# A change to a kernel

A Trainium2 kernel in Tile for eight cores. Each change is traced through the code before it is run; then its result is given, and at the end why.

## The inputs

From the reference program:

~~~python
D_MODEL = 1024
BATCH = 1
SEQ = 512
DEPTH = 2
CHUNK = 64
Q_BLOCK = 128
MEM_LEN = 256
BRANCH_D = D_MODEL // 2
N_BRANCH = 3
CONV_D = BRANCH_D
CONV_K = 31
DIFF_HEADS = 4
DIFF_DH = D_MODEL // 16
DIFF_VD = 2 * DIFF_DH
DIFF_D = DIFF_HEADS * DIFF_VD
GMLP_D = BRANCH_D
GMLP_GROUPS = 4
GMLP_GD = GMLP_D // GMLP_GROUPS
GMLP_CHUNK = 128
N_REL_BUCKETS = 32
REL_MAX_DIST = 128
XATTN_HEADS = 4
XATTN_DH = D_MODEL // 8
XATTN_D = XATTN_HEADS * XATTN_DH
D_FF = 2816
FFN_K = 3
EPS = 1e-6
NEG_INF = -1e30
COL_A = 2 * CONV_D
COL_QK = DIFF_HEADS * 2 * DIFF_DH
COL_V = DIFF_D
COL_C = 2 * GMLP_D
COL_G = N_BRANCH * D_MODEL
IN_COLS = COL_A + 2 * COL_QK + COL_V + COL_C + COL_G
SPLITS = (COL_A, COL_A + COL_QK, COL_A + 2 * COL_QK, COL_A + 2 * COL_QK + COL_V, COL_A + 2 * COL_QK + COL_V + COL_C)
kernel_name = 'hybrid_chunk_causal_encoder'
~~~

## The kernel

This version passes the check below. Parts that the changes do not touch are left out, as marked.

~~~python
import math
from contextlib import ExitStack
import numpy as np
import ml_dtypes
from concourse import mybir
import concourse.bass as bass
BF = mybir.dt.bfloat16
F32 = mybir.dt.float32
FH = mybir.dt.float16
AF = mybir.ActivationFunctionType
ALU = mybir.AluOpType
AX = mybir.AxisListType
G = [list(range(8))]
DEPTH = 2
EPS = 1e-6
DEBUG = None
def input_shard_spec():
    A = ("core_a", "core_b", "hbm")
    return {
        "x": (None, A, None),
        "w_xkv": (None, None, A),
        "w_down": (None, A, None),
        "rel_bias": (None, ("core_a", "core_b")),
        "conv_w": (None, None, A),
        "conv_b": (None, A),
    }
def _bucket(rel):
    n = np.abs(rel)
    lr = np.log(np.maximum(n, 1).astype(np.float32) / np.float32(8)).astype(np.float32) / np.float32(math.log(16))
    large = np.minimum(8 + (lr * np.float32(8)).astype(np.int32), 15)
    return np.where(rel > 0, 16, 0) + np.where(n < 8, n, large)
def kernel(tc, ins, outs):
    nc = tc.nc
    bf = ml_dtypes.bfloat16
    pid = nc.partition_id()
    oh = np.zeros((128, 640), np.float32)
    rel = np.arange(-511, 128)
# ... lines 38 to 41 left out
    cA_d = nc.inline_tensor(np.concatenate([eye, eye[::-1], id2, cmb], 1).astype(bf), name="c_a")
    oh_d = nc.inline_tensor(oh[0:32].astype(bf), name="c_b")
    cm = np.zeros((8, 128, 66), np.float32)
    for r in range(8):
        cm[r, :, 0:64] = (np.arange(128)[:, None] <= 64 * (r % 2) + np.arange(64)[None, :])
        cm[r, :, 64 + r // 4] = 1.0
    cm_d = nc.inline_tensor(cm.astype(bf), name="c_dyn")
    wvec_d = nc.dram_tensor("wvec_scratch", [1, 640], BF)
    dbg_n = [0]
    def dbg(name, ap):
        if DEBUG is None:
            return
        shape = list(ap.shape)
        t = nc.dram_tensor("dbg_" + name, shape, ap.dtype)
        DEBUG.append("dbg_" + name)
        nc.sync.dma_start(out=t[tuple(slice(None) for _ in shape)], in_=ap)
    with (
        tc.manual_schedule(engines={mybir.EngineType.SP, mybir.EngineType.Pool, mybir.EngineType.PE, mybir.EngineType.DVE, mybir.EngineType.Activation}),
        tc.sbuf_pool(name="const", bufs=1) as cp,
        tc.sbuf_pool(name="wts", bufs=1) as wp,
        tc.sbuf_pool(name="act", bufs=1) as ap_,
        tc.sbuf_pool(name="tmp", bufs=2) as tp,
        tc.psum_pool(name="pmm", bufs=5) as pm,
        tc.psum_pool(name="ptr", bufs=2) as pt,
        tc.psum_pool(name="po", bufs=1) as po,
    ):
        ld = nc.sync
        def mm_tile(shape=(128, 512)):
            return pm.tile(list(shape), F32, name="mm")
        def tr_tile(shape=(128, 512), dt=FH):
            return pt.tile(list(shape), dt, name="tr")
        def bcast_load(eng, tile_ap, src_ap, n):
            eng.dma_start(out=tile_ap, in_=src_ap.unsqueeze(0).to_broadcast([n] + list(src_ap.shape)))
        xb = cp.tile([128, 512], BF, name="xb")
        nc.sync.dma_start(out=xb[0:64, :], in_=ins["x"][0][:, 0:512])
        nc.sync.dma_start(out=xb[64:128, :], in_=ins["x"][0][:, 512:1024])
        mhalf = cp.tile([128, 4], F32, name="mhalf")
        nc.gpsimd.memset(mhalf[:], -0.5)
        warm = cp.tile([128, 1], F32, name="warm")
        nc.scalar.activation(out=warm[:], in_=mhalf[:, 0:1], func=AF.Exp)
        cA = cp.tile([128, 448], BF, name="cA")
        nc.sync.dma_start(out=cA[:], in_=cA_d[:, :])
        ident, flip, id2 = cA[:, 0:128], cA[:, 128:256], cA[:, 256:320]
        def gb_load(src, nm, eng):
            t = cp.tile([128, 2, 512], BF, name=nm)
            for h in range(2):
                bcast_load(eng, t[64 * h:64 * h + 64, :, :], src[:, 512 * h:512 * h + 512], 64)
            return t
        G_mix = gb_load(ins["norm_mix_g"], "G_mix", nc.sync)
        tab = cp.tile([32, 1], BF, name="tab")
        nc.sync.dma_start(out=tab[:], in_=ins["rel_bias"][:, :])
        onehot = ap_.tile([32, 640], BF, name="onehot", tag="gs")
        nc.sync.dma_start(out=onehot[:], in_=oh_d[:, :])
        W = {}
        def kview(ap):
            return ap.rearrange("(k p) f -> p k f", p=128)
        def load_win_a(l):
            w = ins["w_in"][l]
            wqk = wp.tile([128, 8, 128], BF, name="wqk")
            ld.dma_start(out=wqk[:, :, 0:64], in_=kview(w[:, bass.ds(1024 + pid * 64, 64)]))
            ld.dma_start(out=wqk[:, :, 64:128], in_=kview(w[:, bass.ds(1536 + pid * 64, 64)]))
            W["wqk"] = wqk
        def load_wa(l):
            w = ins["w_in"][l]
            wa = wp.tile([128, 8, 128], BF, name="wa")
            ld.dma_start(out=wa[:, :, 0:64], in_=kview(w[:, bass.ds(pid * 64, 64)]))
            ld.dma_start(out=wa[:, :, 64:128], in_=kview(w[:, bass.ds(512 + pid * 64, 64)]))
            W["wa"] = wa
        def load_wv(l):
            w = ins["w_in"][l]
            wv = wp.tile([128, 8, 128], BF, name="wv")
            ld.dma_start(out=wv[:], in_=kview(w[:, bass.ds(2048 + (pid // 2) * 128, 128)]))
            W["wv"] = wv
        def load_wg(l, which=(2, 0, 1)):
            w = ins["w_in"][l]
            if which[0] == 2:
                wg_ = wp.tile([128, 3, 8, 128], BF, name="wg")
                W["wg"] = wg_
            for i in which:
                ld.dma_start(out=W["wg"][:, i, :, :], in_=kview(w[:, bass.ds(3584 + 1024 * i + pid * 128, 128)]))
        def load_wc(l, which=(0, 1, 2, 3)):
            w = ins["w_in"][l]
            if which[0] == 0:
                wc_ = wp.tile([128, 8, 1024], BF, name="wc", tag="wc")
                W["wc"] = wc_
            for q in which:
                ld.dma_start(out=W["wc"][:, 2 * q:2 * q + 2, :], in_=kview(w[256 * q:256 * q + 256, 2560:3584]))
        def load_br(l, which=(2, 0, 1)):
            if which[0] == 2:
                wbr_ = wp.tile([128, 3, 4, 1024], BF, name="wbr", tag="wbr")
                W["br"] = wbr_
            wbr = W["br"]
            for i in which:
                for q in range(2):
                    ld.dma_start(out=wbr[:, i, 2 * q:2 * q + 2, :], in_=kview(ins["w_br"][l, i][256 * q:256 * q + 256, :]))
        def load_out(l):
            wout = wp.tile([128, 8, 1024], BF, name="wout")
            for q in range(4):
                ld.dma_start(out=wout[:, 2 * q:2 * q + 2, :], in_=kview(ins["w_out"][l][256 * q:256 * q + 256, :]))
            W["out"] = wout
        def load_x(l):
            wxx = wp.tile([128, 8192], BF, name="wxx", tag="wc")
            wxq = wxx[:, 0:4096].rearrange("p (k f) -> p k f", k=8)
            wxo = wxx[:, 4096:8192].rearrange("p (k f) -> p k f", k=4)
            for q in range(2):
                ld.dma_start(out=wxq[:, 4 * q:4 * q + 4, :], in_=kview(ins["w_xq"][l][512 * q:512 * q + 512, :]))
            for q in range(2):
                ld.dma_start(out=wxo[:, 2 * q:2 * q + 2, :], in_=kview(ins["w_xo"][l][256 * q:256 * q + 256, :]))
            W["x"] = (wxq, wxo)
        def load_ffn(l):
            wff = wp.tile([128, 8704], BF, name="wff", tag="wbr")
            wup = wff[:, 0:5632].rearrange("p (k f) -> p k f", k=8)
            wdn = wff[:, 5632:8704].rearrange("p (k f) -> p k f", k=3)
            for gq in range(2):
                for q in range(2):
                    ld.dma_start(out=wup[:, 4 * q:4 * q + 4, 352 * gq:352 * gq + 352],
                                 in_=kview(ins["w_up"][l][512 * q:512 * q + 512, bass.ds(2816 * gq + pid * 352, 352)]))
            ld.dma_start(out=wdn[:, 0:2, :], in_=kview(ins["w_down"][l][0:256, :]))
            ld.dma_start(out=wdn[:96, 2, :], in_=ins["w_down"][l][256:352, :])
            W["ffn"] = (wup, wdn)
        scr = cp.tile([1, 8], FH, name="scr")
        def hold(ap):
            nc.sync.dma_start(out=scr[:], in_=ap)
        identh = cp.tile([128, 128], FH, name="identh")
        identf = cp.tile([128, 128], F32, name="identf")
        nc.vector.tensor_copy(out=identf[:], in_=ident)
        nc.vector.tensor_copy(out=identh[:], in_=ident)
        cmbt = cp.tile([128, 128], F32, name="cmbt")
        nc.vector.tensor_copy(out=cmbt[:], in_=cA[:, 320:448])
        id2h = cp.tile([128, 64], F32, name="id2h")
        nc.vector.tensor_scalar(out=id2h[:], in0=id2, scalar1=0.5, scalar2=None, op0=ALU.mult)
        glu = ap_.tile([128, 544], FH, name="glu")
        nc.gpsimd.memset(glu[:], 0.0)
        ones = cp.tile([1, 128], BF, name="ones")
        nc.gpsimd.memset(ones[:], 1.0)
        def rstd_of(src, p, n, scale, eps):
            v = tp.tile([128, 4], F32, name="rv")
            nc.vector.tensor_scalar(out=v[:p, :n], in0=src, scalar1=scale, scalar2=eps, op0=ALU.mult, op1=ALU.add)
            r = tp.tile([128, 4], F32, name="rr")
            nc.gpsimd.tensor_tensor(out=r[:p, :n], in0=v[:p, :n], in1=mhalf[:p, :n], op=ALU.pow)
            return r
        X = ap_.tile([128, 512], F32, name="X")
        nc.vector.tensor_copy(out=X[:], in_=xb[:])
        HV = (slice(0, 256), slice(256, 512))
        def upd_gain(gt, upd=None):
            ss = tp.tile([128, 2], F32, name="ss")
            h = tp.tile([128, 512], F32, name="hx", bufs=1)
            for i, q in enumerate(HV):
                if upd is not None:
                    upd(i, q)
                junk = tp.tile([128, 256], FH, name="junk")
                nc.scalar.activation(out=junk[:], in_=X[:, q], func=AF.Square, accum_out=ss[:, i:i + 1])
                nc.vector.tensor_tensor(out=h[:, q], in0=X[:, q], in1=gt[:, q], op=ALU.mult)
            return h, ss
        def add_from(pss, c):
            def upd(i, q):
                nc.vector.scalar_tensor_tensor(out=X[:, q], in0=pss[i][:, 0:256], scalar=c, in1=X[:, q], op0=ALU.mult, op1=ALU.add)
            return upd
        def fill(n):
            if n > 0:
                ps = po.tile([128, 512], F32, name="fill_ps", tag="o_ps")
                for _ in range(n):
                    nc.tensor.matmul(ps[:], lhsT=ident, rhs=xb[:], start=True, stop=True)
        def sumsq_rows(ss):
            ps = mm_tile()
            for i in range(2):
                nc.tensor.matmul(ps[:, 0:1], lhsT=cmbt[:], rhs=ss[:, i:i + 1], start=(i == 0), stop=(i == 1))
            return ps
        def transp_f(h, mid=None):
            trs = []
            for q in range(2):
                if q == 1 and mid is not None:
                    mid()
                trf = pt.tile([128, 256], F32, name="tr")
                for j in range(2):
                    nc.tensor.transpose(trf[:, 128 * j:128 * j + 128], h[:, 256 * q + 128 * j:256 * q + 128 * j + 128], identf[:])
                trs.append(trf)
            return trs
        def transp_and_rstd(h, ss):
            res = []
            trf = transp_f(h, lambda: res.append(sumsq_rows(ss)))
            return trf, rstd_of(res[0][:, 0:1], 128, 1, 1.0 / 1024, EPS)
        def norm_T(gt, nm, upd=None, mid=None):
            h, ss = upd_gain(gt, upd)
            if upd is not None:
                fill(2)
            trf, r = transp_and_rstd(h, ss)
            if mid is not None:
                mid()
            else:
                fill(2)
            rb = mm_tile()
            nc.tensor.matmul(rb[:, 0:64], lhsT=r[:, 0:1].to_broadcast([128, 128]), rhs=id2h[:], start=True, stop=True)
            if mid is None:
                fill(2)
            rbs = tp.tile([128, 64], F32, name="rbs")
            nc.scalar.copy(out=rbs[:], in_=rb[:, 0:64])
            hs = ap_.tile([128, 512], FH, name=nm)
            for q in range(2):
                nc.vector.tensor_tensor(out=hs[:, 256 * q:256 * q + 256].rearrange("p (m t) -> p m t", m=4),
                                        in0=trf[q][:].rearrange("p (m t) -> p m t", m=4),
                                        in1=rbs[:].unsqueeze(1).to_broadcast([128, 4, 64]), op=ALU.mult)
            return hs
        def kt_of(m):
            return 4 * (m % 2) + m // 2
        def allgather(dst, src, pat="R p f -> S p R f"):
            with tc.collective(replica_groups=G, shared_outs=[dst], sems=1) as cc:
                inc = cc.remote_dma_broadcast_einops(dst, src, remote_sem=cc.sems[0], repeat=pat)
                cc.wait_inc(cc.sems[0], inc, acquire=[dst])
        def ag_T(cg, dst, src):
            sv = src[:].rearrange("p (m f) -> p m f", m=8)
            incs = [cg.remote_dma_broadcast_einops(dst[:, 4 * q:4 * q + 4, :], sv[:, 4 * q:4 * q + 4, :], remote_sem=cg.sems[q],
                                                   repeat="R p m f -> S p m (R f)") for q in range(2)]
            for q in range(2):
                cg.wait_inc(cg.sems[q], incs[q], acquire=[dst[:, 4 * q:4 * q + 4, :]])
        def allgather_T(dst, src):
            with tc.collective(replica_groups=G, shared_outs=[dst[:]], sems=2) as cg:
                ag_T(cg, dst, src)
        def alltoall(dst, src, pat="R p S f -> S p R f"):
            with tc.collective(replica_groups=G, shared_outs=[dst], sems=1) as cc:
                inc = cc.remote_dma_broadcast_einops(dst, src, remote_sem=cc.sems[0], rearrange=pat)
                cc.wait_inc(cc.sems[0], inc, acquire=[dst])
        load_win_a(0)
        load_wa(0)
        dynt = cp.tile([128, 66], BF, name="dynt")
        nc.gpsimd.dma_start(out=dynt[:], in_=cm_d[bass.ds(pid, 1)].rearrange("o p c -> (o p) c"))
        cbt = cp.tile([1, 2, 64], BF, name="cbt")
        nc.gpsimd.dma_start(out=cbt[:], in_=ins["conv_b"][:, :].unsqueeze(0))
        gbr = cp.tile([6, 128], BF, name="gbr")
        nc.gpsimd.dma_start(out=gbr[:], in_=ins["gate_b"][:, :, bass.ds(pid * 128, 128)].rearrange("l a b -> (l a) b"))
        wl = cp.tile([32, 128], BF, name="wl")
        nc.gpsimd.memset(wl[:], 0.0)
        for l in range(DEPTH):
            nc.sync.dma_start(out=wl[16 * l:16 * l + 15, :], in_=ins["conv_w"][l][0:30, :].rearrange("(a b) c -> a (b c)", b=2))
            nc.sync.dma_start(out=wl[16 * l + 15:16 * l + 16, 0:64], in_=ins["conv_w"][l][30:31, :])
        Bt = cp.tile([128, 512], BF, name="Bt")
        wvec = ap_.tile([1, 640], BF, name="wvec", tag="act2")
        wv_pss = []
        def bias_mm():
            wv_ps, wv_ps2 = mm_tile(), mm_tile()
            nc.tensor.matmul(wv_ps[0:1, :], lhsT=tab[:, 0:1], rhs=onehot[:, 0:512], start=True, stop=True)
            nc.tensor.matmul(wv_ps2[0:1, 0:128], lhsT=tab[:, 0:1], rhs=onehot[:, 512:640], start=True, stop=True)
            wv_pss.extend((wv_ps, wv_ps2))
        hT = ap_.tile([128, 8, 512], FH, name="hT1", tag="hT")
        with tc.collective(replica_groups=G, shared_outs=[hT[:]], sems=2) as cg:
            hs = norm_T(G_mix[:, 0, :], "hs1", mid=bias_mm)
            fill(5)
            hold(hs[0:1, 0:8])
            ag_T(cg, hT, hs)
        nc.scalar.copy(out=wvec[:, 0:512], in_=wv_pss[0][0:1, :])
        nc.scalar.copy(out=wvec[:, 512:640], in_=wv_pss[1][0:1, 0:128])
        nc.scalar.dma_start(out=wvec_d[:, :], in_=wvec[:])
        nc.scalar.dma_start(out=Bt[:], in_=bass.AP(wvec_d, 0, [[1, 128], [1, 512]]))
        load_wv(0)
        nc.gpsimd.memset(Bt[64:128, 448:512], -1e30)
        load_wc(0)
        def row_load(nm, p):
            t = cp.tile([p, 2, 512], BF, name=nm + "_t")
            bcast_load(nc.sync, t[:], ins[nm][:, :], p)
            return t
        P_glg, P_glb = row_load("gmlp_ln_g", 128), row_load("gmlp_ln_b", 128)
        load_wg(0, (2,))
        wsl = ap_.tile([64, 8, 128], BF, name="wsl", tag="h2")
        nc.sync.dma_start(out=wsl[:], in_=ins["w_s"][:, :, bass.ds((pid % 2) * 64, 64), :].rearrange("l g t s -> t (l g) s"))
        bsl = cp.tile([1, 8, 64], BF, name="bsl")
        nc.sync.dma_start(out=bsl[:], in_=ins["b_s"][:, :, bass.ds((pid % 2) * 64, 64)].rearrange("l g t -> (l g) t").unsqueeze(0))
        lamt = ap_.tile([64, 4, 2, 64], BF, name="lamt", tag="hs3")
        for i, nm in enumerate(("lam_q1", "lam_q2", "lam_k1", "lam_k2")):
            bcast_load(nc.sync, lamt[:, i, :, :], ins[nm][:, :], 64)
        sgr = cp.tile([2, 128], BF, name="sgr")
        nc.sync.dma_start(out=sgr[:], in_=ins["subln_g"][:, :])
        load_wg(0, (0, 1))
        clr = cp.tile([16, 128], BF, name="clr")
        nc.sync.dma_start(out=clr[0:8, :], in_=ins["conv_ln_g"][:, :].rearrange("l (k p) -> (l k) p", p=128))
        nc.sync.dma_start(out=clr[8:16, :], in_=ins["conv_ln_b"][:, :].rearrange("l (k p) -> (l k) p", p=128))
        M = {}
        def load_mem():
            M["mgr"] = cp.tile([128, 2, 8], BF, name="mgr")
            nc.sync.dma_start(out=M["mgr"][:], in_=ins["norm_mem_g"][:, :].rearrange("l (p k) -> p l k", k=8))
            memr_ = ap_.tile([128, 2, 1024], BF, name="memr", tag="dR")
            M["memr"] = memr_[:]
            m0 = ap_.tile([128, 4096], BF, name="mem0", tag="kvR0")
            m1 = ap_.tile([128, 4096], BF, name="mem1", tag="kvR1")
            wkv1 = cp.tile([128, 8, 128], BF, name="wkv1")
# ... lines 326 to 328 left out
            M["lo"] = [m[:, 3072:4096].rearrange("p (k f) -> p k f", k=8) for m in (m0, m1)]
            nc.sync.dma_start(out=M["memr"], in_=ins["mem"][0].rearrange("(a p) f -> p a f", p=128))
            for l in range(DEPTH):
                nc.sync.dma_start(out=M["wkv"][l], in_=ins["w_xkv"][l].rearrange("(p k) f -> p k f", k=8))
        mg = cp.tile([128, 16], F32, name="mg")
        mr = cp.tile([128, 2], F32, name="mr")
        mss = cp.tile([128, 2], F32, name="mss")
        def mem_sq():
            memr = M["memr"]
            mjunk = tp.tile([128, 1024], BF, name="mjunk", bufs=1, tag="mC")
            for a in range(2):
                nc.scalar.activation(out=mjunk[:], in_=memr[:, a, :], func=AF.Square, accum_out=mss[:, a:a + 1])
        def mem_T():
            memr = M["memr"]
            nc.vector.tensor_copy(out=mg[:], in_=M["mgr"][:].rearrange("p l k -> p (l k)"))
            mrr = rstd_of(mss[:], 128, 2, 1.0 / 1024, EPS)
            for q in range(2):
                tr = pt.tile([128, 1024], BF, name="tr")
                for i in range(4):
                    for a in range(2):
                        nc.tensor.transpose(tr[:, 256 * i + 128 * a:256 * i + 128 * a + 128], memr[:, a, 4 * q + i::8], ident)
                nc.vector.tensor_copy(out=M["T"][:, 4 * q:4 * q + 4, :].rearrange("p k t -> p (k t)"), in_=tr[:])
            nc.vector.tensor_copy(out=mr[:], in_=mrr[:, 0:2])
        kvs = ap_.tile([128, 2, 512], FH, name="kvs")
        selt = cp.tile([128, 2], F32, name="selt")
        def mem_w(l):
            for k in range(8):
                nc.scalar.activation(out=M["hi"][l][:, k, :], in_=M["wkv"][l][:, k, :], func=AF.Copy, scale=mg[:, 8 * l + k:8 * l + k + 1])
                nc.vector.scalar_tensor_tensor(out=M["lo"][l][:, k, :], in0=M["wkv"][l][:, k, :], scalar=mg[:, 8 * l + k:8 * l + k + 1],
                                               in1=M["hi"][l][:, k, :], op0=ALU.mult, op1=ALU.subtract)
        def mem_kv_mm(l):
            pkv = mm_tile()
            for a in range(2):
                for hl, gw in enumerate((M["hi"][l], M["lo"][l])):
                    for k in range(8):
                        nc.tensor.matmul(pkv[:, 128 * a:128 * a + 128], lhsT=M["T"][:, k, 128 * a:128 * a + 128], rhs=gw[:, k, :],
                                         start=(hl + k == 0), stop=(hl + k == 8))
            tok = tp.tile([128, 256], F32, name="tok", tag="zT", bufs=1)
            for a in range(2):
                nc.vector.tensor_scalar(out=tok[:, 128 * a:128 * a + 128], in0=pkv[:, 128 * a:128 * a + 128], scalar1=mr[:, a:a + 1], scalar2=None, op0=ALU.mult)
            return tok
        def mem_kv_fin(l, tok):
            trk = pt.tile([128, 256], F32, name="tr")
            for a in range(2):
                nc.tensor.transpose(trk[:, 128 * a:128 * a + 128], tok[:, 128 * a:128 * a + 128], identf[:])
            nc.vector.tensor_scalar(out=tok[:], in0=tok[:], scalar1=selt[:, 1:2], scalar2=None, op0=ALU.mult)
            tk2 = tp.tile([128, 256], F32, name="tk2", tag="thT", bufs=1)
            nc.vector.scalar_tensor_tensor(out=tk2[:], in0=trk[:], scalar=selt[:, 0:1], in1=tok[:], op0=ALU.mult, op1=ALU.add)
            nc.vector.tensor_copy(out=kvs[:, l, 0:256], in_=tk2[:])
            nc.vector.tensor_tensor(out=kvs[:, l, 256:512], in0=tk2[:], in1=kvs[:, l, 0:256], op=ALU.subtract)
        wcol = cp.tile([128, 32], BF, name="wcol")
        def setup_wcol():
            tr = tr_tile(dt=BF)
            nc.tensor.transpose(tr[:, 0:32], wl[:], ident[0:32, 0:32])
            nc.vector.tensor_scalar(out=wcol[:], in0=tr[:, 0:32], scalar1=0.5, scalar2=None, op0=ALU.mult)
        diag = []
        def make_diag(l):
            d = cp.tile([128, 16, 64], BF, name=f"diag{l}")
            nc.gpsimd.tensor_tensor(out=d[:], in0=id2.unsqueeze(1).to_broadcast([128, 16, 64]),
                                    in1=wcol[:, 16 * l:16 * l + 16].unsqueeze(2).to_broadcast([128, 16, 64]), op=ALU.mult)
            diag.append(d)
        gbias = cp.tile([128, 6], F32, name="gbias")
        def setup_gbias():
            tr = tr_tile(dt=BF)
            nc.tensor.transpose(tr[:, 0:6], gbr[:], ident[0:6, 0:6])
            nc.vector.tensor_scalar(out=gbias[:], in0=tr[:, 0:6], scalar1=0.5, scalar2=None, op0=ALU.mult)
        wsT, fc = [], None
        g_x = [None] * DEPTH
        def setup_ws():
            for l in range(DEPTH):
                tr = tr_tile(dt=BF)
                for g in range(4):
                    nc.tensor.transpose(tr[:, 64 * g:64 * g + 64], wsl[:, 4 * l + g, :], ident[0:64, 0:64])
                t = cp.tile([128, 4, 64], BF, name=f"wsT{l}")
                nc.vector.tensor_tensor(out=t[:], in0=tr[:, 0:256].rearrange("p (g t) -> p g t", g=4),
                                        in1=dynt[:, 0:64].unsqueeze(1).to_broadcast([128, 4, 64]), op=ALU.mult)
                wsT.append(t)
        neglam = cp.tile([64, 2], F32, name="neglam")
        subg = cp.tile([128, 2], F32, name="subg")
        clc = cp.tile([128, 16], F32, name="clc")
        def setup_lam():
            lp = ap_.tile([64, 4, 64], F32, name="lp", tag="xPT")
            nc.vector.tensor_tensor(out=lp[:].rearrange("p (a b) c -> p a b c", a=2), in0=lamt[:, 0:2, :, :], in1=lamt[:, 2:4, :, :], op=ALU.mult)
            ls = cp.tile([64, 4], F32, name="ls")
            nc.vector.tensor_reduce(out=ls[:], in_=lp[:], axis=AX.X, op=ALU.add)
            le = cp.tile([64, 4], F32, name="le")
            nc.scalar.activation(out=le[:], in_=ls[:], func=AF.Exp)
            nc.vector.tensor_tensor(out=neglam[:], in0=le[:, 2:4], in1=le[:, 0:2], op=ALU.subtract)
            for l in range(DEPTH):
                nc.vector.tensor_scalar(out=neglam[:, l:l + 1], in0=neglam[:, l:l + 1], scalar1=-(0.8 - 0.6 * math.exp(-0.3 * l)), scalar2=None, op0=ALU.add)
        def setup_cols():
            tr = tr_tile(dt=BF)
            nc.tensor.transpose(tr[:, 0:2], sgr[:], ident[0:2, 0:2])
            nc.tensor.transpose(tr[:, 2:18], clr[:], ident[0:16, 0:16])
            for l in range(DEPTH):
                li = 0.8 - 0.6 * math.exp(-0.3 * l)
                nc.vector.tensor_scalar(out=subg[:, l:l + 1], in0=tr[:, l:l + 1], scalar1=2.0 * (1.0 - li), scalar2=None, op0=ALU.mult)
            nc.vector.tensor_copy(out=clc[:], in_=tr[:, 2:18])
        def load_fc():
            fcr = ap_.tile([4, 2, 2, 352], BF, name="fcr", tag="dR")
            for gq in range(2):
                nc.sync.dma_start(out=fcr[0:3, :, gq, :], in_=ins["ffn_conv_w"][:, :, bass.ds(2816 * gq + pid * 352, 352)].rearrange("l t c -> t l c"))
                nc.sync.dma_start(out=fcr[3:4, :, gq, :], in_=ins["ffn_conv_b"][:, bass.ds(2816 * gq + pid * 352, 352)].unsqueeze(0))
            return fcr
        def setup_fc(fcr):
            fc = cp.tile([128, 6, 8], F32, name="fc")
# ... lines 435 to 447 left out
        def gelu_stages(ps, out, shape):
            p, n = shape
            sq = tp.tile([128, 512], F32, name="gsq", tag="fy0")
            arg = tp.tile([128, 512], F32, name="garg", tag="fy1")
            th = tp.tile([128, 512], F32, name="gth", tag="fth")
# ... lines 453 to 461 left out
        def gelu2(ps, out, shape):
            for _ in gelu_stages(ps, out, shape):
                pass
        kv_sent = False
        for l in range(DEPTH):
            wqk, wa, wv = W["wqk"], W["wa"], W["wv"]
            wg, wc = W["wg"], W["wc"]
            cR = ap_.tile([64, 8, 64], FH, name="cR")
            oR = ap_.tile([64, 8, 128], F32, name="oR")
            gR = ap_.tile([128, 3, 8, 64], FH, name="gR")
            wcol_stack = ExitStack()
            cc = wcol_stack.enter_context(tc.collective(replica_groups=G, shared_outs=[cR[:], oR[:], gR[:]], sems=5))
            def exch(k, dst, src):
                inc = cc.remote_dma_broadcast_einops(dst, src, remote_sem=cc.sems[k], rearrange="R p S f -> S p R f")
                cc.wait_inc(cc.sems[k], inc, acquire=[dst])
            def u_mm():
                u_ps = mm_tile((128, 512))
                for g in range(4):
                    for m in range(8):
                        nc.tensor.matmul(u_ps[:, 64 * g:64 * g + 64], lhsT=wc[:, kt_of(m), 128 * g:128 * g + 128], rhs=hs[:, 64 * m:64 * m + 64],
                                         start=(m == 0), stop=(m == 7))
                return u_ps
            def u_part():
                u_ps = u_mm()
                u2 = ap_.tile([128, 256], F32, name="u2")
                gelu2(u_ps[:, 0:256], u2[:], (128, 256))
                return u2
            def v_mm():
                v_ps = mm_tile()
                for m in range(8):
                    nc.tensor.matmul(v_ps[:], lhsT=hT[:, m, bass.ds((pid // 2) * 128, 128)], rhs=wc[:, kt_of(m), 512:1024], start=(m == 0), stop=(m == 7))
                return v_ps
            def v_gelu(v_ps):
                v2 = tp.tile([128, 512], F32, name="v2", bufs=1)
                gelu2(v_ps[:], v2[:], (128, 512))
                return v2
            def v_norm(v2):
                st = tp.tile([128, 6], F32, name="bst")
                nc.vector.bn_stats(out=st[:], in_=v2[:])
                mv = tp.tile([128, 2], F32, name="bmv")
                nc.vector.bn_aggr(out=mv[:], in_=st[:])
                r = rstd_of(mv[:, 1:2], 128, 1, 1.0, 4 * EPS)
                vh = tp.tile([128, 512], F32, name="vh", bufs=1)
                nc.vector.scalar_tensor_tensor(out=vh[:], in0=v2[:], scalar=mv[:, 0:1], in1=P_glg[:, l, :], op0=ALU.subtract, op1=ALU.mult)
                vn = tp.tile([128, 512], FH, name="vn", bufs=1)
                nc.vector.scalar_tensor_tensor(out=vn[:], in0=vh[:], scalar=r[:, 0:1], in1=P_glb[:, l, :], op0=ALU.mult, op1=ALU.add)
                return vn
# ... lines 509 to 514 left out
            qT = ap_.tile([64, 512], FH, name="qT")
            kT = ap_.tile([64, 512], FH, name="kT")
# ... lines 517 to 525 left out
            tb = tp.tile([64, 512], F32, name="tb", bufs=1)
            nc.scalar.activation(out=tb[:], in_=ps[64:128, :], func=AF.Tanh, scale=0.5)
            sm = tp.tile([128, 4], F32, name="psum_")
            prs, spss = {}, {}
            def score(i):
                n = 128 * (i + 1)
                s_ps = mm_tile()
                nc.tensor.matmul(s_ps[:, 0:n], lhsT=flip, rhs=Bt[:, 384 - 128 * i:512], start=True, stop=False)
                nc.tensor.matmul(s_ps[:, 0:n], lhsT=qT[:, 128 * i:128 * i + 128], rhs=kT[:, 0:n], start=False, stop=True)
                spss[i] = s_ps
            def soft(i):
                n = 128 * (i + 1)
                s_ps = spss[i]
                nm = tp.tile([128, 1], F32, name="nmax")
                nc.vector.tensor_reduce(out=nm[:], in_=s_ps[:, 0:n], axis=AX.X, op=ALU.max, negate=True)
                pr = tp.tile([128, n], FH, name=f"prob{i}", bufs=1)
                nc.scalar.activation(out=pr[:], in_=s_ps[:, 0:n], func=AF.Exp, bias=nm[:], accum_out=sm[:, i:i + 1])
                prs[i] = pr
            def glu_part():
                nc.vector.scalar_tensor_tensor(out=glu[0:64, 30:542], in0=tb[:], scalar=1.0, in1=ps[0:64, :], op0=ALU.add, op1=ALU.mult)
                nc.vector.tensor_copy(out=glu[64:128, 29:541], in_=glu[0:64, 30:542])
# ... lines 547 to 557 left out
            ri = tp.tile([128, 4], F32, name="rinv")
            nc.vector.reciprocal(out=ri[:], in_=sm[:])
            if l > 0:
                v2 = v_gelu(v_ps)
            psv = mm_tile()
            for t in range(4):
                for m in range(8):
                    nc.tensor.matmul(psv[:, 128 * t:128 * t + 128], lhsT=hT[:, m, 128 * t:128 * t + 128], rhs=wv[:, kt_of(m), :],
                                     start=(m == 0), stop=(m == 7))
            V = ap_.tile([128, 4, 128], FH, name="V")
            nc.scalar.copy(out=V[:].rearrange("p a b -> p (a b)"), in_=psv[:])
            if l == 0:
                v_ps = v_mm()
            PTs = {}
            def ptr(i):
                n = 128 * (i + 1)
                tr = tr_tile()
                for j in range(i + 1):
                    nc.tensor.transpose(tr[:, 128 * j:128 * j + 128], prs[i][:, 128 * j:128 * j + 128], identh[:])
                PTi = ap_.tile([128, i + 1, 128], FH, name=f"PT{i}")
                nc.vector.tensor_copy(out=PTi[:, 0:i + 1, :].rearrange("p a b -> p (a b)"), in_=tr[:, 0:n])
                PTs[i] = PTi
            c_ps = mm_tile()
            def conv(b):
                nc.tensor.matmul(c_ps[:, 64 * b:64 * b + 64], lhsT=ones[:], rhs=cbt[:, l, :], start=True, stop=False)
                for i in range(16):
                    nc.tensor.matmul(c_ps[:, 64 * b:64 * b + 64], lhsT=glu[:, 128 * b + 2 * i:128 * b + 2 * i + 128], rhs=diag[l][:, i, :],
                                     start=False, stop=(i == 15))
# ... lines 586 to 592 left out
            o_ps = po.tile([128, 4, 128], F32, name="o_ps")
# ... lines 594 to 596 left out
            o_s = ap_.tile([64, 4, 2, 128], F32, name="o_s", tag="xPT32")
            for hh in range(2):
                nc.vector.tensor_tensor(out=o_s[:, :, hh, :], in0=o_ps[64 * hh:64 * hh + 64, :, :],
                                        in1=ri[64 * hh:64 * hh + 64, :].unsqueeze(2).to_broadcast([64, 4, 128]), op=ALU.mult)
            exch(1, oR[:], o_s[:].rearrange("p i h v -> p (i h) v"))
            conv(3)
            c_s = ap_.tile([64, 4, 2, 64], FH, name="c_s")
            for hh in range(2):
                nc.scalar.copy(out=c_s[:, :, hh, :], in_=c_ps[64 * hh:64 * hh + 64, 0:256].rearrange("p (b c) -> p b c", b=4))
            exch(0, cR[:], c_s[:].rearrange("p b h c -> p (b h) c"))
            if l == 0:
                load_mem()
                load_br(0, (2, 1))
                v2 = tp.tile([128, 512], F32, name="v2", bufs=1)
                u2 = ap_.tile([128, 256], F32, name="u2")
# ... lines 612 to 621 left out
                next(su_)
            else:
                vn = v_norm(v2)
            gs = ap_.tile([128, 3, 8, 64], FH, name="gs")
            def gate(i):
                ps = mm_tile()
                for m in range(8):
                    nc.tensor.matmul(ps[:], lhsT=wg[:, i, kt_of(m), :], rhs=hT[:, m, :], start=(m == 0), stop=(m == 7))
                nc.scalar.activation(out=gs[:, i, :, :].rearrange("p s t -> p (s t)"), in_=ps[:], func=AF.Tanh, scale=0.5,
                                     bias=gbias[:, 3 * l + i:3 * l + i + 1])
                exch(2 + i, gR[:, i, :, :], gs[:, i, :, :])
            def sv_part():
                sv_ps = mm_tile()
                for g in range(4):
                    nc.tensor.matmul(sv_ps[:, 64 * g:64 * g + 64], lhsT=ones[:], rhs=bsl[:, 4 * l + g, :], start=True, stop=False)
                    nc.tensor.matmul(sv_ps[:, 64 * g:64 * g + 64], lhsT=vn[:, 128 * g:128 * g + 128], rhs=wsT[l][:, g, :], start=False, stop=True)
                ycT = ap_.tile([128, 4, 64], FH, name="ycT")
                nc.vector.tensor_tensor(out=ycT[:].rearrange("p a b -> p (a b)"), in0=sv_ps[:, 0:256], in1=u2[:], op=ALU.mult)
                dbg(f"yc{l}", ycT[:])
                return ycT
            gate(2)
            if l == 0:
                vn = v_norm(v2)
                nc.vector.tensor_copy(out=selt[:], in_=dynt[:, 64:66])
                gate(0)
                setup_ws()
                setup_lam()
                setup_cols()
                mem_sq()
                gate(1)
                hold(gs[0:1, 1, 0, 0:8])
                load_br(0, (0,))
                load_out(0)
                G_x = gb_load(ins["norm_xattn_g"], "G_x", nc.sync)
                load_x(0)
                fcr = load_fc()
                G_f = gb_load(ins["norm_ffn_g"], "G_f", nc.sync)
                g_fin = cp.tile([128, 512], BF, name="g_fin")
                for h in range(2):
                    bcast_load(nc.sync, g_fin[64 * h:64 * h + 64, :], ins["norm_final_g"][512 * h:512 * h + 512], 64)
            od = tp.tile([64, 4, 128], F32, name="od", bufs=1)
            o4 = oR[:].rearrange("p (h m) v -> p h m v", m=2)
            nc.vector.scalar_tensor_tensor(out=od[:], in0=o4[:, :, 1, :], scalar=neglam[:, l:l + 1], in1=o4[:, :, 0, :], op0=ALU.mult, op1=ALU.add)
            oss = tp.tile([64, 4], F32, name="oss")
            ojk = tp.tile([64, 128], FH, name="ojk", bufs=1)
# ... lines 667 to 669 left out
            st = tp.tile([64, 6], F32, name="bst2")
            nc.vector.bn_stats(out=st[:], in_=cRf)
            mv = tp.tile([64, 2], F32, name="bmv2")
            nc.vector.bn_aggr(out=mv[:], in_=st[:])
            rc = rstd_of(mv[:, 1:2], 64, 1, 1.0, EPS)
            ro = rstd_of(oss[:], 64, 4, 1.0 / 128, EPS)
            if l > 0:
                gate(0)
            ycT = sv_part()
            za = tp.tile([64, 512], F32, name="za", bufs=1)
            nc.vector.tensor_scalar(out=za[:], in0=cRf, scalar1=mv[:, 0:1], scalar2=rc[:64, 0:1], op0=ALU.subtract, op1=ALU.mult)
            rdg = tp.tile([64, 4, 64], F32, name="rdg", bufs=1)
            nc.vector.tensor_tensor(out=rdg[:], in0=identf[0:64, 0:64].unsqueeze(1).to_broadcast([64, 4, 64]),
                                    in1=ro[:64, 0:4].unsqueeze(2).to_broadcast([64, 4, 64]), op=ALU.mult)
            if l == 0:
                mem_T()
                mem_w(0)
                tok = mem_kv_mm(0)
                make_diag(1)
                mem_kv_fin(0, tok)
            else:
                gate(1)
            wbr, wout = W["br"], W["out"]
            def br(i, yT):
                b_ps = mm_tile()
                for f in range(8):
                    for k in range(4):
                        nc.tensor.matmul(b_ps[:, 64 * f:64 * f + 64], lhsT=wbr[:, i, k, 128 * f:128 * f + 128], rhs=yT[:, k, :],
                                         start=(k == 0), stop=(k == 3))
                return b_ps
            def gmul(out, i, b_ps, q):
                nc.vector.scalar_tensor_tensor(out=out[:, q], in0=gR[:, i, :, :].rearrange("p r t -> p (r t)")[:, q], scalar=1.0,
                                               in1=b_ps[:, q], op0=ALU.add, op1=ALU.mult)
            ALL = slice(0, 512)
            trz = pt.tile([128, 256], F32, name="tr")
            for k in range(4):
                nc.tensor.transpose(trz[:, 64 * k:64 * k + 64], za[:, 128 * k:128 * k + 128], identf[0:64, 0:64])
            zT = tp.tile([128, 4, 64], F32, name="zT", bufs=1)
            thT = tp.tile([128, 4, 64], F32, name="thT", bufs=1)
            nc.vector.tensor_tensor(out=zT[:], in0=trz[:].rearrange("p (k t) -> p k t", k=4),
                                    in1=clc[:, 4 * l:4 * l + 4].unsqueeze(2).to_broadcast([128, 4, 64]), op=ALU.mult)
            nc.vector.tensor_tensor(out=zT[:], in0=zT[:], in1=clc[:, 8 + 4 * l:12 + 4 * l].unsqueeze(2).to_broadcast([128, 4, 64]), op=ALU.add)
            nc.scalar.activation(out=thT[:], in_=zT[:], func=AF.Tanh, scale=0.5)
            tr = pt.tile([128, 256], F32, name="tr")
            for k in range(4):
                nc.tensor.matmul(tr[:, 64 * k:64 * k + 64], lhsT=od[:, k, :], rhs=rdg[:, k, :], start=True, stop=True)
            bC = br(2, ycT)
            ybT = ap_.tile([128, 4, 64], FH, name="ybT")
            nc.scalar.activation(out=ybT[:].rearrange("p a b -> p (a b)"), in_=tr[:], func=AF.Identity, scale=subg[:, l:l + 1])
            yaT = ap_.tile([128, 4, 64], FH, name="yaT")
# ... lines 720 to 722 left out
            mC = tp.tile([128, 512], F32, name="mC", bufs=1)
            gmul(mC, 2, bC, ALL)
            mA = tp.tile([128, 512], F32, name="mA", bufs=1, tag="vh")
            mB = tp.tile([128, 512], F32, name="mB", bufs=1, tag="v2")
            order = (1, 0) if l == 0 else (0, 1)
            b1 = br(order[0], (yaT, ybT)[order[0]])
            gmul(mA, order[0], b1, ALL)
            nc.vector.tensor_tensor(out=mC[:], in0=mC[:], in1=mA[:], op=ALU.add)
            b2 = br(order[1], (yaT, ybT)[order[1]])
            mT = ap_.tile([128, 8, 64], FH, name="mT")
# ... lines 733 to 736 left out
            fill(3)
            w_pss = [mm_tile(), mm_tile()]
            for f0 in (0, 4):
                for q in range(2):
# ... lines 741 to 746 left out
            kvR = ap_.tile([128, 8, 512], FH, name=f"kvR{l}")
# ... lines 748 to 762 left out
            h2 = ap_.tile([128, 2, 512], FH, name="h2")
            for i, q in enumerate(HV):
                nc.scalar.copy(out=h2[:, 0, q], in_=trf[i][:])
                nc.vector.tensor_tensor(out=h2[:, 1, q], in0=trf[i][:], in1=h2[:, 0, q], op=ALU.subtract)
            rs = tp.tile([128, 1], F32, name="xrs")
            nc.vector.tensor_scalar(out=rs[:], in0=r[:, 0:1], scalar1=128 ** -0.5, scalar2=None, op0=ALU.mult)
            q_ps = mm_tile()
            for g in range(4):
                for hl in range(2):
# ... lines 772 to 775 left out
            xq = ap_.tile([128, 2, 4, 64], FH, name="xq")
# ... lines 777 to 779 left out
            nm = tp.tile([128, 2], F32, name="xnm")
            xp = tp.tile([128, 2, 256], FH, name="xp", bufs=1)
            sm = tp.tile([128, 2], F32, name="xsm")
            ri = tp.tile([128, 2], F32, name="xri")
            xPT = ap_.tile([128, 4, 128], FH, name="xPT")
# ... lines 785 to 811 left out
            xoT = ap_.tile([128, 4, 64], FH, name="xoT")
# ... lines 813 to 832 left out
            hF = ap_.tile([128, 8, 512], FH, name="hT2", tag="hT")
# ... lines 834 to 841 left out
            def conv_taps(ps, y, f, t0, t1, base):
                p = f.shape[0]
                nc.scalar.activation(out=y[:p, t0:t1], in_=ps[:p, t0 - base:t1 - base], func=AF.Identity, scale=f[:, 4 * l + 2:4 * l + 3],
                                     bias=f[:, 4 * l + 3:4 * l + 4])
                for d in (1, 2):
                    lo = max(t0, d)
                    nc.vector.scalar_tensor_tensor(out=y[:p, lo:t1], in0=ps[:p, lo - d - base:t1 - d - base], scalar=f[:, 4 * l + 2 - d:4 * l + 3 - d],
                                                   in1=y[:p, lo:t1], op0=ALU.mult, op1=ALU.add)
            def silu(p, y, th):
                nc.vector.scalar_tensor_tensor(out=y[:p, :], in0=th[:p, :], scalar=1.0, in1=y[:p, :], op0=ALU.add, op1=ALU.mult)
            for j in range(3):
                p = 128 if j < 2 else 96
                a = ap_.tile([128, 512], FH, name=f"act{j}")
                ys = []
                for gq in range(2):
                    c0 = 352 * gq + 128 * j
                    f = fc[:p, 3 * gq + j, :]
                    y = tp.tile([128, 512], F32, name=f"fy{gq}")
# ... lines 860 to 868 left out
                    if gq == 0:
                        th = tp.tile([128, 512], F32, name="fth")
# ... lines 871 to 879 left out
            ds_ = ap_.tile([128, 8, 512], FH, name="ds_", tag="hT")
            dR = ap_.tile([128, 8, 512], FH, name="dR")
# ... lines 882 to 910 left out
            def upd_ffn(i, q):
                ps = mm_tile()
                for R in range(8):
                    nc.tensor.matmul(ps[:, 0:256], lhsT=identh[:], rhs=dR[:, R, q], start=(R == 0), stop=(R == 7))
                nc.vector.scalar_tensor_tensor(out=X[:, q], in0=ps[:, 0:256], scalar=0.5, in1=X[:, q], op0=ALU.mult, op1=ALU.add)
            if l + 1 < DEPTH:
                hs = norm_T(G_mix[:, l + 1, :], "hs1", upd_ffn)
                dbg(f"xffn{l}", X[:])
                hT = ap_.tile([128, 8, 512], FH, name="hT1", tag="hT")
# ... lines 920 to 926 left out
        hfin = tp.tile([128, 512], BF, name="hfin", bufs=1)
        nc.vector.tensor_scalar(out=hfin[:, 0:256], in0=h[:, 0:256], scalar1=r[:, 0:1], scalar2=None, op0=ALU.mult)
        nc.scalar.activation(out=hfin[:, 256:512], in_=h[:, 256:512], func=AF.Copy, scale=r[:, 0:1])
        fin = ap_.tile([128, 8, 512], BF, name="hT2", tag="hT")
# ... lines 931 to 940 left out
~~~

## The check

Each version is built for the chip and then run in the instruction-level simulator with its race detector on. The run must end, and the outputs must be finite and agree with the reference within bounds. A version can fail by a data race, a semaphore race, a deadlock, NaN or inf, wrong values, a read of memory that it has not written, or a refusal by the build. The simulator fills memory that was never written with NaN and refuses most reads of bytes that still belong to an earlier tile. Tile gives a tile its slot at its first write; tiles of one tag take their slots in the order in which the code first writes them, while other ready work may be reordered; a deadlock over slots is found when the kernel is built. The race detector takes semaphore waits and drains, with what follows from them, as order. Queue order serves between TensorE's matmuls and transposes, except in the row-tile case below; on another engine it does not order a compute instruction's write after an earlier compute instruction's read, whatever the distance. It also counts as data races, when nothing orders them, two engines on one PSUM bank and 32-partition quadrant, reads included; two matmuls from different row tiles of one tiling mode into one bank and quadrant; and two Pool instructions in which different Q7 cores both read or both write the same 16 partitions, the cores being counted from each operand's start partition. A wait on an engine's compute instruction covers its earlier compute instructions. Most reads of SBUF or PSUM bytes last written under another tensor's name are refused, padding included.

## Change 1, to the kernel above

~~~diff
--- before.py
+++ after.py
@@ -72,6 +72,10 @@
             return pt.tile(list(shape), dt, name="tr")
         def bcast_load(eng, tile_ap, src_ap, n):
             eng.dma_start(out=tile_ap, in_=src_ap.unsqueeze(0).to_broadcast([n] + list(src_ap.shape)))
+        tab = cp.tile([32, 1], BF, name="tab")
+        nc.scalar.dma_start(out=tab[:], in_=ins["rel_bias"][:, :])
+        onehot = ap_.tile([32, 640], BF, name="onehot", tag="gs")
+        nc.scalar.dma_start(out=onehot[:], in_=oh_d[:, :])
         xb = cp.tile([128, 512], BF, name="xb")
         nc.sync.dma_start(out=xb[0:64, :], in_=ins["x"][0][:, 0:512])
         nc.sync.dma_start(out=xb[64:128, :], in_=ins["x"][0][:, 512:1024])
@@ -87,11 +91,14 @@
             for h in range(2):
                 bcast_load(eng, t[64 * h:64 * h + 64, :, :], src[:, 512 * h:512 * h + 512], 64)
             return t
+        Bt = cp.tile([128, 512], BF, name="Bt")
+        wvec = ap_.tile([1, 640], BF, name="wvec", tag="act2")
+        wv_ps, wv_ps2 = mm_tile(), mm_tile()
+        nc.tensor.matmul(wv_ps[0:1, :], lhsT=tab[:, 0:1], rhs=onehot[:, 0:512], start=True, stop=True)
+        nc.tensor.matmul(wv_ps2[0:1, 0:128], lhsT=tab[:, 0:1], rhs=onehot[:, 512:640], start=True, stop=True)
+        nc.scalar.copy(out=wvec[:, 0:512], in_=wv_ps[0:1, :])
+        nc.scalar.copy(out=wvec[:, 512:640], in_=wv_ps2[0:1, 0:128])
         G_mix = gb_load(ins["norm_mix_g"], "G_mix", nc.sync)
-        tab = cp.tile([32, 1], BF, name="tab")
-        nc.sync.dma_start(out=tab[:], in_=ins["rel_bias"][:, :])
-        onehot = ap_.tile([32, 640], BF, name="onehot", tag="gs")
-        nc.sync.dma_start(out=onehot[:], in_=oh_d[:, :])
         W = {}
         def kview(ap):
             return ap.rearrange("(k p) f -> p k f", p=128)
@@ -175,9 +182,9 @@
         ones = cp.tile([1, 128], BF, name="ones")
         nc.gpsimd.memset(ones[:], 1.0)
         def rstd_of(src, p, n, scale, eps):
-            v = tp.tile([128, 4], F32, name="rv")
+            v = tp.tile([128, 4], F32, name="rv", bufs=4)
             nc.vector.tensor_scalar(out=v[:p, :n], in0=src, scalar1=scale, scalar2=eps, op0=ALU.mult, op1=ALU.add)
-            r = tp.tile([128, 4], F32, name="rr")
+            r = tp.tile([128, 4], F32, name="rr", bufs=4)
             nc.gpsimd.tensor_tensor(out=r[:p, :n], in0=v[:p, :n], in1=mhalf[:p, :n], op=ALU.pow)
             return r
         X = ap_.tile([128, 512], F32, name="X")
@@ -262,37 +269,27 @@
                 inc = cc.remote_dma_broadcast_einops(dst, src, remote_sem=cc.sems[0], rearrange=pat)
                 cc.wait_inc(cc.sems[0], inc, acquire=[dst])
         load_win_a(0)
+        nc.sync.dma_start(out=wvec_d[:, :], in_=wvec[:])
         load_wa(0)
-        dynt = cp.tile([128, 66], BF, name="dynt")
-        nc.gpsimd.dma_start(out=dynt[:], in_=cm_d[bass.ds(pid, 1)].rearrange("o p c -> (o p) c"))
-        cbt = cp.tile([1, 2, 64], BF, name="cbt")
-        nc.gpsimd.dma_start(out=cbt[:], in_=ins["conv_b"][:, :].unsqueeze(0))
-        gbr = cp.tile([6, 128], BF, name="gbr")
-        nc.gpsimd.dma_start(out=gbr[:], in_=ins["gate_b"][:, :, bass.ds(pid * 128, 128)].rearrange("l a b -> (l a) b"))
         wl = cp.tile([32, 128], BF, name="wl")
         nc.gpsimd.memset(wl[:], 0.0)
         for l in range(DEPTH):
             nc.sync.dma_start(out=wl[16 * l:16 * l + 15, :], in_=ins["conv_w"][l][0:30, :].rearrange("(a b) c -> a (b c)", b=2))
             nc.sync.dma_start(out=wl[16 * l + 15:16 * l + 16, 0:64], in_=ins["conv_w"][l][30:31, :])
-        Bt = cp.tile([128, 512], BF, name="Bt")
-        wvec = ap_.tile([1, 640], BF, name="wvec", tag="act2")
-        wv_pss = []
-        def bias_mm():
-            wv_ps, wv_ps2 = mm_tile(), mm_tile()
-            nc.tensor.matmul(wv_ps[0:1, :], lhsT=tab[:, 0:1], rhs=onehot[:, 0:512], start=True, stop=True)
-            nc.tensor.matmul(wv_ps2[0:1, 0:128], lhsT=tab[:, 0:1], rhs=onehot[:, 512:640], start=True, stop=True)
-            wv_pss.extend((wv_ps, wv_ps2))
         hT = ap_.tile([128, 8, 512], FH, name="hT1", tag="hT")
         with tc.collective(replica_groups=G, shared_outs=[hT[:]], sems=2) as cg:
-            hs = norm_T(G_mix[:, 0, :], "hs1", mid=bias_mm)
+            hs = norm_T(G_mix[:, 0, :], "hs1", mid=lambda: None)
             fill(5)
+            nc.sync.dma_start(out=Bt[:], in_=bass.AP(wvec_d, 0, [[1, 128], [1, 512]]))
             hold(hs[0:1, 0:8])
             ag_T(cg, hT, hs)
-        nc.scalar.copy(out=wvec[:, 0:512], in_=wv_pss[0][0:1, :])
-        nc.scalar.copy(out=wvec[:, 512:640], in_=wv_pss[1][0:1, 0:128])
-        nc.scalar.dma_start(out=wvec_d[:, :], in_=wvec[:])
-        nc.scalar.dma_start(out=Bt[:], in_=bass.AP(wvec_d, 0, [[1, 128], [1, 512]]))
         load_wv(0)
+        dynt = cp.tile([128, 66], BF, name="dynt")
+        nc.sync.dma_start(out=dynt[:], in_=cm_d[bass.ds(pid, 1)].rearrange("o p c -> (o p) c"))
+        cbt = cp.tile([1, 2, 64], BF, name="cbt")
+        nc.sync.dma_start(out=cbt[:], in_=ins["conv_b"][:, :].unsqueeze(0))
+        gbr = cp.tile([6, 128], BF, name="gbr")
+        nc.sync.dma_start(out=gbr[:], in_=ins["gate_b"][:, :, bass.ds(pid * 128, 128)].rearrange("l a b -> (l a) b"))
         nc.gpsimd.memset(Bt[64:128, 448:512], -1e30)
         load_wc(0)
         def row_load(nm, p):
@@ -643,11 +640,9 @@
             if l == 0:
                 vn = v_norm(v2)
                 nc.vector.tensor_copy(out=selt[:], in_=dynt[:, 64:66])
+                mem_sq()
                 gate(0)
-                setup_ws()
                 setup_lam()
-                setup_cols()
-                mem_sq()
                 gate(1)
                 hold(gs[0:1, 1, 0, 0:8])
                 load_br(0, (0,))
@@ -675,6 +670,10 @@
             ro = rstd_of(oss[:], 64, 4, 1.0 / 128, EPS)
             if l > 0:
                 gate(0)
+            else:
+                setup_ws()
+                setup_cols()
+                mem_T()
             ycT = sv_part()
             za = tp.tile([64, 512], F32, name="za", bufs=1)
             nc.vector.tensor_scalar(out=za[:], in0=cRf, scalar1=mv[:, 0:1], scalar2=rc[:64, 0:1], op0=ALU.subtract, op1=ALU.mult)
@@ -682,7 +681,6 @@
             nc.vector.tensor_tensor(out=rdg[:], in0=identf[0:64, 0:64].unsqueeze(1).to_broadcast([64, 4, 64]),
                                     in1=ro[:64, 0:4].unsqueeze(2).to_broadcast([64, 4, 64]), op=ALU.mult)
             if l == 0:
-                mem_T()
                 mem_w(0)
                 tok = mem_kv_mm(0)
                 make_diag(1)
~~~

### Trace

1. The hunks in order.
- `tab` and `onehot` (tag "gs") are created first and loaded on `nc.scalar` instead of `nc.sync`.
- `Bt`, `wvec` (tag "act2"), both bias matmuls (two "mm" PSUM tiles) and both `wvec` copies move ahead of `G_mix`.
- `rv` and `rr` get `bufs=4` instead of the pool's 2.
- The `wvec_d` store moves to `nc.sync` between `load_win_a(0)` and `load_wa(0)`. `bias_mm` goes, and `mid` becomes an empty lambda. The `Bt` load moves to `nc.sync`, inside the collective and before `hold`.
- `dynt`, `cbt`, `gbr` move from the Pool queue to the SP queue, after `load_wv(0)`.
- At l == 0, `mem_sq` goes ahead of `gate(0)`. `setup_ws`, `setup_cols`, `mem_T` go after `ro`, before `sv_part`. `mem_T` leaves its place before `mem_w(0)`.

2. Is each name defined and written before its first read in the early part? `mm_tile` is defined just above `bcast_load`, and `oh_d` and `wvec_d` before the pools. `tab[:, 0:1]` is [32, 1] and `onehot[:, 0:512]` is [32, 512], so the product is [1, 512] fp32, one bank. The second matmul gives [1, 128]. Scalar reads both from PSUM into `wvec[:, 0:512]` and `wvec[:, 512:640]`, all 640 elements. Scalar's order is two DMA issues, the `warm` Exp, then two copies. The copies wait on PE, and PE waits only on those two DMAs, so there is no cycle.

3. Does a queue stall for ever on the new SP order? SP issues `xb`, `cA`, `G_mix`, `load_win_a(0)`, then the `wvec_d` store, which waits for the two Scalar copies. Those need nothing that SP issues. Later comes the `Bt` load, then `hold(hs[0:1, 0:8])`, which waits for `norm_T`. Its inputs `xb`, `cA`, `G_mix` were issued earlier. No instruction waits on an SP entry behind the entry that blocks it.

4. Is the DRAM round trip ordered? The Trainium skill's DMA page says two DMAs on the same queue are not ordered and that the dependent one needs the first one's completion semaphore. Store and load both name `wvec_d`; the store is written before the load, and dependencies are tracked by tensor access. The queue changes, but the names and the write-then-read relation do not. The old pair also sat on one queue, where only a tracked wait could order it. The load covers offsets up to 127 + 511 = 638, below 640. Every byte read has been stored.

5. `nc.gpsimd.memset(Bt[64:128, 448:512], -1e30)` still follows the `Bt` load in the text, so its write over the load's bytes is a tracked write after write. `score` reads `Bt` later.

6. Are the moved small loads legal on SP? The same page restricts casts to the Pool queue. `cm_d` is inline bf16 and `dynt` is BF, so no cast occurs there. `conv_b` and `gate_b` go into BF tiles. Their dtype is not printed, but `conv_w`, `b_s` and `conv_ln_b` already go by SP into BF tiles. A mixed set of input dtypes has no sign in the code. Dynamic `bass.ds(pid…)` sources are used on SP by `load_win_a`. The readers (`conv`, `setup_gbias`, `setup_ws`, `selt`) all stand inside the layer loop or are called from it, after the loads.

7. PSUM tag "mm", 5 slots. The first tiles are now `wv_ps`, `wv_ps2`, then the `sumsq_rows` tile, `rb`, and later ones. The two bias tiles are released by the early Scalar copies, which comes sooner than before. No reader stands behind a later claimant.

8. Tags "rv" and "rr": could the moved `mem_T` starve? At l == 0 the printed calls are `norm_T` (1), `v_norm` (2), `rc` (3), `ro` (4), `mrr` in `mem_T` (5). `za` reads `rc` and `rdg` reads `ro`, both after `mem_T` on DVE. With two slots, `mrr` would need `rc`'s slot while `rc`'s reader stood behind it, a cycle. With four slots, `mrr` takes the slot of call 1, whose last reader is the `rb` matmul, long finished. `rc` and `ro` stay live in slots 3 and 4. Then `mr` copies `mrr` inside `mem_T`. Growth is two more 16-byte tiles per tag, padded, a small amount.

9. Tag "tr", 2 slots, in the new block: `setup_ws` takes A and B, `setup_cols` takes A, and `mem_T` takes B and A. Each tile's DVE reader follows its transposes in the same order on DVE, before any later claim on that slot needs it. `sv_part` uses "mm". `trz` comes afterwards. The two kinds of in-order queue never cross.

10. DVE now meets `od`, which needs the `oR` exchange, before the `setup_ws` evacuations. Does the exchange need PE work that has moved behind them? `exch(1, …)` follows `o_s`, and `exch(0, …)` follows `c_s`, both well before `gate(2)`. All three gates on PE also stand before `setup_ws`. So each core sends without needing the moved block, and DVE's wait is met.

11. Tag "dR": `memr` and `fcr` share one slot. `load_fc` is written before `mem_T`, whose transposes read `memr`, so SP holds the `fcr` DMA until `mem_T` ends. Does `mem_T` need anything that SP issues behind `fcr`? It needs `memr`, `mgr`, `ident` and `mss`, all issued or computed earlier. `setup_ws` and `setup_cols`, now ahead of it on PE, need `wsl`, `dynt`, `sgr`, `clr`, all loaded before the loop. `G_f` and `g_fin`, queued behind, are read only later. Moving `mem_T` earlier shortens the stall.

12. `mem_sq` before `gate(0)`: Scalar waits for `memr`, issued by `load_mem` after `exch(0)`. `load_br(0, (2, 1))` is behind it, and nothing printed ahead of it on SP waits for `gate(0)`. `mjunk` (tag "mC") is first written before `mC`, as previously. Lines 612 to 621 are left out and not guessed at.

13. Consumers: `wsT[0]` is filled before `sv_part` reads it. `subg` and `clc` are filled before `ybT` and `zT`. `neglam` is filled before `od`. `mg` and `M["T"]` are ready before `mem_w(0)` and `mem_kv_mm(0)`. The placement of `M["T"]` is in left-out lines, but its order against `mem_w` and the other `M` users is unchanged.

14. Weighing: no printed line gives a failure. The riskiest new access is the fifth `rr` tile, claimed while `rc` and `ro` are live, and `bufs=4` closes it. Next comes the `wvec_d` round trip, closed by the tracked write-then-read. The forecast is that the version passes, with a little doubt left for unseen lines.

Verdict before the run: it passes the check (chance of passing: 86 in 100).

### Result

The version passed the check.

## Why change 1 passed

A near version deadlocked:

~~~text
concourse.bass_interp.DeadlockException: Deadlock detected!
Tile rr_689 (needed by I-690, InstTensorTensor from kernel.py::188) is waiting for a slot of tag 'rr' (without tag= or offset=, a tile's tag is its name) of pool 'tmp' (bufs=2); all of that tag's slots are held by rr_660, rr_664.
Tile wff_961 (needed by I-962, InstDMACopy from kernel.py::164) is waiting for a slot of tag 'wbr' of pool 'wts' (bufs=1); all of that tag's slots are held by wbr_501.
If the tiles on a line above must be live at the same time, raise bufs= for their tag or give some of them another tag.
[cut]
~~~

From that version to this one:

~~~diff
--- before.py
+++ after.py
@@ -183,7 +183,7 @@
         nc.gpsimd.memset(ones[:], 1.0)
         def rstd_of(src, p, n, scale, eps):
-            v = tp.tile([128, 4], F32, name="rv")
+            v = tp.tile([128, 4], F32, name="rv", bufs=4)
             nc.vector.tensor_scalar(out=v[:p, :n], in0=src, scalar1=scale, scalar2=eps, op0=ALU.mult, op1=ALU.add)
-            r = tp.tile([128, 4], F32, name="rr")
+            r = tp.tile([128, 4], F32, name="rr", bufs=4)
             nc.gpsimd.tensor_tensor(out=r[:p, :n], in0=v[:p, :n], in1=mhalf[:p, :n], op=ALU.pow)
             return r
~~~

The tightest place is the `rr` tag of pool `tmp`. `mem_T` now runs after `rc = rstd_of(mv[:, 1:2], 64, 1, 1.0, EPS)` and `ro = rstd_of(oss[:], 64, 4, 1.0 / 128, EPS)`, but before `za` reads `rc` and `rdg` reads `ro`. Its `mrr = rstd_of(mss[:], 128, 2, 1.0 / 1024, EPS)` is therefore a third `rr` tile while two are still unread.

The near version kept the pool's two slots. Its message says that `rr_689`, needed by a tensor-tensor instruction, waits for a slot of tag `rr` (bufs=2), both held by `rr_660` and `rr_664`. Those are likely `rc` and `ro`, with `rr_689` as `mrr`; the message does not give the Python names. In the text, `mr`, the copy of `mrr`, precedes `za` and `rdg` on the Vector engine, so the readers that would free a slot stand behind work that needs one. The `wff_961` line, tag `wbr`, is likely a follower: `wbr` is read by `br`, later in the layer.

With `bufs=4` on `rr`, `mrr` takes a slot whose earlier tile is finished. The rule, from the message, is that a tile waits until a slot of its tag is free.

The trace in hindsight. The forecast was right. Step 8 decided it: it counted `rc`, `ro` and `mrr` as live together and named the cycle two slots would give, which the near version's deadlock bears out. Its count holds for the printed calls: `norm_T` 1, `v_norm` 2, `rc` 3, `ro` 4, `mrr` 5; the fifth takes the first's slot, long read.

Steps 10 and 12 rest partly on left-out lines, which step 12 says; step 6 infers the dtypes of `conv_b` and `gate_b`, which are not printed. The pass settles the doubts about those loads, the `wvec_d` round trip and the `dR` order for the simulator; nothing here was run on a chip.

To carry over. When a call that takes a tile from a shared helper tag is moved between other calls of that helper and the readers of their results, count the tiles live at that point against the tag's `bufs`, with the engine order of the freeing readers.
